# Overlap of the last MLP double's down products with the first chunk's gate stage, with new chore pacing and reload positions

A Trainium2 kernel in Tile, reviewed for correctness before it was run.

## The reference

~~~python
import math
import jax, jax.numpy as jnp
from jax import lax
import numpy as np
D_MODEL = 1024
BATCH = 1
SEQ = 512
DEPTH = 1
DEC_BATCH = 1
DEC_SEQ = 1024
PAST_LEN = 128
HEAD_DIM = 64
N_Q_HEADS = 8
N_KV_HEADS = 2
GROUP = N_Q_HEADS // N_KV_HEADS
ATTN_W = N_Q_HEADS * HEAD_DIM
KV_W = N_KV_HEADS * HEAD_DIM
POOL_WINDOWS = (2, 4, 8, 16)
POOL_CH = 128
POOL_W = POOL_CH * len(POOL_WINDOWS)
MIX_W = ATTN_W + POOL_W
IN_W = ATTN_W + 2 * KV_W + POOL_W
D_FF = 4 * D_MODEL
PLE_DIM = 256
GRID_W = 64
ROPE_THETA = 10000.0
ROPE_PAIRS = HEAD_DIM // 4
Q_BLOCK = 128
EPS = 1e-6
kernel_name = "hybrid_gqa_pool_encoder"
def _rmsnorm(x, g):
    xf = x.astype(jnp.float32)
    y = xf * lax.rsqrt(jnp.mean(xf * xf, axis=-1, keepdims=True) + EPS)
    return (y * g.astype(jnp.float32)).astype(x.dtype)
def _grid_angles(T):
    rows = T // GRID_W
    row = jnp.repeat(jnp.arange(rows, dtype=jnp.float32), GRID_W)
    col = jnp.tile(jnp.arange(GRID_W, dtype=jnp.float32), rows)
    inv_freq = ROPE_THETA ** (-jnp.arange(ROPE_PAIRS, dtype=jnp.float32) / ROPE_PAIRS)
    return row[:, None] * inv_freq[None, :], col[:, None] * inv_freq[None, :]
def _rope_half(x, ang):
    x1, x2 = x[..., :ROPE_PAIRS], x[..., ROPE_PAIRS:]
    c = jnp.cos(ang)[None, :, None, :]
    s = jnp.sin(ang)[None, :, None, :]
    return jnp.concatenate([x1 * c - x2 * s, x2 * c + x1 * s], axis=-1)
def _axial_rope(x, ang_row, ang_col):
    xf = x.astype(jnp.float32)
    half = HEAD_DIM // 2
    y = jnp.concatenate([_rope_half(xf[..., :half], ang_row),
                         _rope_half(xf[..., half:], ang_col)], axis=-1)
    return y.astype(x.dtype)
def _attention(q, k, v, q_g, k_g):
    B, T = q.shape[0], q.shape[1]
    ang_row, ang_col = _grid_angles(T)
    q = _axial_rope(_rmsnorm(q, q_g), ang_row, ang_col)
    k = _axial_rope(_rmsnorm(k, k_g), ang_row, ang_col)
    scale = 1.0 / math.sqrt(HEAD_DIM)
    nb = T // Q_BLOCK
    qb = q.reshape(B, nb, Q_BLOCK, N_KV_HEADS, GROUP, HEAD_DIM).transpose(1, 0, 2, 3, 4, 5)
    def block(qi):
        s = jnp.einsum('bqkgd,bskd->bkgqs', qi, k).astype(jnp.float32) * scale
        p = jax.nn.softmax(s, axis=-1).astype(v.dtype)
        return jnp.einsum('bkgqs,bskd->bqkgd', p, v)
    o = lax.map(block, qb)
    return o.transpose(1, 0, 2, 3, 4, 5).reshape(B, T, ATTN_W)
def _pool_mixer(u, w_pool, pool_scale):
    B, T, C = u.shape
    uf = u.astype(jnp.float32)
    cs = jnp.concatenate([jnp.zeros((B, 1, C), jnp.float32), jnp.cumsum(uf, axis=1)], axis=1)
    t = jnp.arange(T)
    outs = []
    for g, w in enumerate(POOL_WINDOWS):
        half = w // 2
        lo = jnp.clip(t - half, 0, T)
        hi = jnp.clip(t + half, 0, T)
        csg = cs[:, :, g * POOL_CH:(g + 1) * POOL_CH]
        win_sum = jnp.take(csg, hi, axis=1) - jnp.take(csg, lo, axis=1)
        mean = win_sum / (hi - lo).astype(jnp.float32)[None, :, None]
        outs.append(mean - uf[:, :, g * POOL_CH:(g + 1) * POOL_CH])
    d = jnp.stack(outs, axis=2).astype(u.dtype)
    y = jnp.einsum('btgc,gcd->btgd', d, w_pool).reshape(B, T, C)
    return y * pool_scale
def _layer(h, p_i, norm_mix_g, w_in, q_norm_g, k_norm_g, w_pool, pool_scale, w_out,
           norm_mlp_g, w_up, w_down, norm_ple_g, w_ple_gate, w_ple_proj):
    B, T, _ = h.shape
    a = _rmsnorm(h, norm_mix_g)
    z = a @ w_in
    q = z[..., :ATTN_W].reshape(B, T, N_Q_HEADS, HEAD_DIM)
    k = z[..., ATTN_W:ATTN_W + KV_W].reshape(B, T, N_KV_HEADS, HEAD_DIM)
    v = z[..., ATTN_W + KV_W:ATTN_W + 2 * KV_W].reshape(B, T, N_KV_HEADS, HEAD_DIM)
    u = z[..., ATTN_W + 2 * KV_W:]
    o_attn = _attention(q, k, v, q_norm_g, k_norm_g)
    o_pool = _pool_mixer(u, w_pool, pool_scale)
    h = h + jnp.concatenate([o_attn, o_pool], axis=-1) @ w_out
    m = _rmsnorm(h, norm_mlp_g)
    h = h + jnp.square(jax.nn.relu(m @ w_up)) @ w_down
    gate = jax.nn.sigmoid((_rmsnorm(h, norm_ple_g) @ w_ple_gate).astype(jnp.float32)).astype(h.dtype)
    h = h + gate * (p_i @ w_ple_proj)
    return h
def _trunk(x, p, norm_mix_g, w_in, q_norm_g, k_norm_g, w_pool, pool_scale, w_out,
           norm_mlp_g, w_up, w_down, norm_ple_g, w_ple_gate, w_ple_proj, final_norm_g):
    h = x
    for i in range(DEPTH):
        h = _layer(h, p[i], norm_mix_g[i], w_in[i], q_norm_g[i], k_norm_g[i], w_pool[i],
                   pool_scale[i], w_out[i], norm_mlp_g[i], w_up[i], w_down[i],
                   norm_ple_g[i], w_ple_gate[i], w_ple_proj[i])
    return _rmsnorm(h, final_norm_g)
def setup_inputs(seed: int = 0) -> dict:
    key = jax.random.key(seed)
    ks = jax.random.split(key, 20)
    f32 = jnp.float32
    def nrm(k, shape, scale):
        return jax.random.normal(k, shape, f32) * scale
    def gain(k, shape):
        return 1.0 + 0.05 * jax.random.normal(k, shape, f32)
    return {
        "x_prompt": nrm(ks[0], (BATCH, SEQ, D_MODEL), 1.0),
        "x_sample": nrm(ks[1], (DEC_BATCH, DEC_SEQ, D_MODEL), 1.0),
        "p_prompt": nrm(ks[2], (DEPTH, BATCH, SEQ, PLE_DIM), 1.0),
        "p_sample": nrm(ks[3], (DEPTH, DEC_BATCH, DEC_SEQ, PLE_DIM), 1.0),
        "norm_mix_g": gain(ks[4], (DEPTH, D_MODEL)),
        "w_in": nrm(ks[5], (DEPTH, D_MODEL, IN_W), D_MODEL ** -0.5),
        "q_norm_g": gain(ks[6], (DEPTH, HEAD_DIM)),
        "k_norm_g": gain(ks[7], (DEPTH, HEAD_DIM)),
        "w_pool": nrm(ks[8], (DEPTH, len(POOL_WINDOWS), POOL_CH, POOL_CH), POOL_CH ** -0.5),
        "pool_scale": gain(ks[9], (DEPTH, POOL_W)),
        "w_out": nrm(ks[10], (DEPTH, MIX_W, D_MODEL), MIX_W ** -0.5),
        "norm_mlp_g": gain(ks[11], (DEPTH, D_MODEL)),
        "w_up": nrm(ks[12], (DEPTH, D_MODEL, D_FF), D_MODEL ** -0.5),
        "w_down": nrm(ks[13], (DEPTH, D_FF, D_MODEL), D_FF ** -0.5),
        "norm_ple_g": gain(ks[14], (DEPTH, D_MODEL)),
        "w_ple_gate": nrm(ks[15], (DEPTH, D_MODEL, D_MODEL), D_MODEL ** -0.5),
        "w_ple_proj": nrm(ks[16], (DEPTH, PLE_DIM, D_MODEL), PLE_DIM ** -0.5),
        "final_norm_g": gain(ks[17], (D_MODEL,)),
    }
def reference(x_prompt, x_sample, p_prompt, p_sample, norm_mix_g, w_in, q_norm_g, k_norm_g,
              w_pool, pool_scale, w_out, norm_mlp_g, w_up, w_down, norm_ple_g, w_ple_gate,
              w_ple_proj, final_norm_g):
    y_prompt = _trunk(x_prompt, p_prompt, norm_mix_g, w_in, q_norm_g, k_norm_g, w_pool, pool_scale,
                      w_out, norm_mlp_g, w_up, w_down, norm_ple_g, w_ple_gate, w_ple_proj, final_norm_g)
    y_sample = _trunk(x_sample, p_sample, norm_mix_g, w_in, q_norm_g, k_norm_g, w_pool, pool_scale,
                      w_out, norm_mlp_g, w_up, w_down, norm_ple_g, w_ple_gate, w_ple_proj, final_norm_g)
    return (y_prompt, y_sample)
_drawn_inputs = setup_inputs
def setup_inputs(seed=0):
    import zlib
    import numpy as np
    out = dict(_drawn_inputs(seed))
    spreads = {}
    factors = {'q_norm_g': 8.0, 'k_norm_g': 8.0, 'norm_ple_g': 24.969}
    for name, (base, spread) in spreads.items():
        noise = np.random.default_rng([zlib.crc32(name.encode()), seed]).standard_normal(out[name].shape)
        drawn = base * np.exp(spread * noise) if base else spread * noise
        out[name] = __import__('jax').numpy.asarray(drawn.astype(out[name].dtype))
    for name, factor in factors.items():
        out[name] = (out[name] * factor).astype(out[name].dtype)
    return out
~~~

## The kernel before

This version passed the check below.

Parts that the change does not touch are left out, as marked.

~~~python
import math
from collections import deque
from contextlib import ExitStack
import concourse.bass as bass
import concourse.tile as tile
from concourse import mybir
from concourse._compat import with_exitstack
F32 = mybir.dt.float32
F32R = mybir.dt.float32r
AF = mybir.ActivationFunctionType
ALU = mybir.AluOpType
AX = mybir.AxisListType
PSUM = bass.MemoryType.PSUM
DRAM = bass.MemoryType.DRAM
NOSYNC = mybir.DependencyInfo(mybir.DependencyClass.NoSync, mybir.DependencyReason.DATA)
P = 128
D = 1024
KD = D // P
EPS = 1e-6
NQ, NKV, HD = 8, 2, 64
NH = NQ + NKV
WINDOWS = (2, 4, 8, 16)
PAD = 8
SEQS = ((0, 4), (4, 8))
NT = 12
NF = 32
CH = 512
SLOT = 2 * (CH + 2 * PAD)
NSLOT = 49
@with_exitstack
def encoder_layer(ctx, tc, xT, xn, xr, pT, w1, w2, w_pool, w_out, w_up, w_down, w_gate, w_proj,
                  g_mix, g_ple, g_mlp, g_fin, q_g, k_g, p_scale, cs, edge, ident, y_out):
    nc = tc.nc
    last_pe = [None]
    ve, sc, gp, sy = nc.vector, nc.scalar, nc.gpsimd, nc.sync
    class pe:
# ... lines 37 to 42 left out
    def load(dst, src):
        ins = sy.dma_start(dst, src).ins
        if last_pe[0] is not None:
            tc.add_manual_dep(ins, last_pe[0].name, NOSYNC, reason="not before its turn")
    def as32(ap):
        return ap.bitcast(F32)
    def flat(ap):
        return as32(ap).rearrange("p a b -> p (a b)" if len(ap.shape) == 3 else "p a b c -> p (a b c)")
    const = ctx.enter_context(tc.tile_pool(name="const", bufs=1))
    small = ctx.enter_context(tc.tile_pool(name="small", bufs=4))
    slots = ctx.enter_context(tc.tile_pool(name="slots", bufs=NSLOT))
    dram = ctx.enter_context(tc.tile_pool(name="dram", bufs=1, space=DRAM))
    pst = ctx.enter_context(tc.tile_pool(name="pst", bufs=2, space=PSUM))
    eng = mybir.EngineType
    ctx.enter_context(tc.manual_schedule(engines={eng.PE, eng.Activation, eng.DVE, eng.Pool}))
    def slot(shape, dt, name):
        n = math.prod(shape[1:])
        full = slots.tile([P, SLOT], dt, tag="s", name=name)
        v = full[:, 0:n]
        if len(shape) == 3:
            v = v.rearrange("p (a b) -> p a b", a=shape[1])
        elif len(shape) == 4:
            v = v.rearrange("p (a b c) -> p a b c", a=shape[1], b=shape[2])
        return v
    def tp_ps(name):
        return pst.tile([P, CH], F32, tag="tp", name=name)
    def psum_tags(side="left", **tags):
        pool = tc.alloc_tile_pool(name="ps_" + "_".join(tags), bufs=1, space=PSUM, side=side, reuse_waits="tile")
        def get(tag, name):
            return pool.tile([P, tags[tag][0] * CH], F32, tag=tag, name=name, bufs=tags[tag][1])
        return get, pool.release
    mhalf = const.tile([P, NH], F32, name="mhalf")
    gp.memset(mhalf, -0.5)
    def rstd_of(ss, eps, name, n=1):
        r = small.tile([P, NH], F32, tag="rstd", name=name, bufs=6)
        gp.tensor_scalar(r[:, :n], ss[:, :n], eps, None, op0=ALU.add)
        gp.tensor_tensor(r[:, :n], r[:, :n], mhalf[:, :n], op=ALU.pow)
        return r
    def three(a, b):
        return ((a[0], b[0]), (a[0], b[1]), (a[1], b[0]))
    qs_d = [dram.tile([P, NQ * P], F32, name=f"qs_d{t}") for t in range(NT)]
    yT_d = [[dram.tile([P, D], F32, name=f"yT_d{c}_{g}") for g in range(4)] for c in range(3)]
    ps, ps_free = psum_tags(z=(3, 2))
    xt, W1, W2 = {}, {}, {}
    def load_x(t, parts=(slice(0, KD),)):
# ... lines 88 to 101 left out
    def stat_x(t, nat):
        ss = small.tile([P, 1], F32, tag="ss", name=f"ssx{t}")
# ... lines 104 to 107 left out
    gmix_sb = const.tile([P, KD], F32, name="gmix_sb")
# ... lines 109 to 138 left out
    for t, x in ((0, x0), (1, x1)):
        load(x[:, tail], xT[t][:, tail])
        raws.append(load_w(2 + t))
    split_x(0, x0, head)
    split_w(0, raws[0])
# ... lines 144 to 148 left out
    for k in range(3, KD):
        if k + 1 < KD:
            raws.append(load_w(k + 1))
        split_w(k, raws[k])
    n0, n1 = load_xn(0), load_xn(1)
# ... lines 154 to 156 left out
    id_sb = const.tile([P, P], F32, name="id_sb")
    load(id_sb, ident)
    gple_sb = const.tile([P, KD], F32, name="gple_sb")
    load(gple_sb, g_ple)
    gmlp_sb = const.tile([P, KD], F32, name="gmlp_sb")
    load(gmlp_sb, g_mlp)
    gfin_sb = const.tile([P, KD], F32, name="gfin_sb")
    load(gfin_sb, g_fin)
    ones_sb = const.tile([P, P], F32R, name="ones_sb")
    gp.memset(as32(ones_sb), 1.0)
    gp.tensor_scalar(ones_sb, as32(ones_sb), 1.0, 1.0, op0=ALU.mult, op1=ALU.mult)
    psc_sb = const.tile([P, 4], F32, name="psc_sb")
    load(psc_sb, p_scale)
    edge_sb = const.tile([P, 4, 2 * PAD], F32, name="edge_sb")
# ... lines 171 to 174 left out
    for nm, g in (("q", q_g), ("k", k_g)):
        graw = small.tile([P, HD], F32, tag="graw", name=f"g{nm}", bufs=2)
        load(graw, g)
        if nm == "k":
            gp.tensor_scalar(graw, graw, 8.0, None, op0=ALU.mult)
        tb = slot([P, 2, 8, HD], F32, f"tab{nm}")
        for i in range(2):
# ... lines 182 to 190 left out
    def mm_k(t, k):
        if k == 0:
            zs[t] = ps("z", f"z{t}")
        z = zs[t]
        hi = [(i, j, 0) for j in range(3) for i in range(2)] if k == 0 and t < 2 else [(i, j, 0) for i in range(2) for j in range(3)]
# ... lines 196 to 213 left out
    def evac(t, s):
# ... lines 215 to 232 left out
        hs = small.tile([P, NH], F32, tag="hs", name=f"hs{t}", bufs=2)
# ... lines 234 to 271 left out
    def turn_qk(t):
# ... lines 273 to 282 left out
        kh, kl = (x[:, :, b * P:(b + 1) * P] for x in ks[c])
        for e, (h, _) in enumerate(swap):
            sc.copy(qs[h, e], qp[h])
        sc.copy(kh, kpv)
        for e, (h, l) in enumerate(swap):
            ve.tensor_tensor(qs[l, e], qp[h], as32(qs[h, e]), op=ALU.subtract)
        ve.tensor_tensor(kl, kpv, as32(kh), op=ALU.subtract)
# ... lines 290 to 294 left out
    def pool_window(c, g):
# ... lines 296 to 302 left out
        yield
        while 2 * h < w:
            lo, hi = lo + h, hi - h
            e.tensor_tensor(oth[:, lo:hi], cur[:, lo - h:hi - h], cur[:, lo + h:hi + h], op=ALU.add)
# ... lines 307 to 319 left out
        e.tensor_tensor(dhl[:, 1], dd, as32(dhl[:, 0]), op=ALU.subtract)
        products.append((clock[0], c, g, dhl))
    products, windows, clock = [], deque(), [0]
    def pool_step():
        while windows:
            try:
                return next(windows[0])
            except StopIteration:
                windows.popleft()
                return
    def pool_product(c, g, dhl):
        py = tp_ps(f"py{c}{g}")
        for i, (w_, d_) in enumerate(three([w[:, g, :] for w in wp], [dhl[:, 0], dhl[:, 1]])):
            pe.matmul(py, w_, d_, start=i == 0, stop=i == 2)
        y = slot([P, 2, CH], F32R, f"y{c}{g}")
# ... lines 335 to 342 left out
    WO = {}
# ... lines 344 to 351 left out
    class Unit:
        def __init__(self, s, t, g):
# ... lines 354 to 357 left out
            self.sums = small.tile([P, 4, 2], F32, tag="sums", name=f"sums{self.id}", bufs=3)
            self.pr, self.S = {}, {}
            self.o = None
            self.pt = {}
        def score(self, j, tag="s"):
            hq, nch = self.g * 4 + j, self.nc
            S = ps(tag, f"S{self.id}{j}") if tag == "s" else tp_ps(f"S{self.id}{j}")
# ... lines 365 to 368 left out
            nm = small.tile([P, 1], F32, tag="nm", name=f"nm{self.id}{j}")
# ... lines 370 to 378 left out
        def norm(self, j):
            rr = small.tile([P, 1], F32, tag="rr", name=f"rr{self.id}{j}")
# ... lines 381 to 432 left out
    cat, yb, ready = {}, {}, []
    chores = deque()
    def wait(n):
        for _ in range(n):
            yield
    def step(n=1):
        while n and chores:
            try:
                next(chores[0])
                n -= 1
            except StopIteration:
                chores.popleft()
    def rsqrt_rows(parts, w, name):
        n = w // P
        ss = tp_ps(f"ss{name}")
        for b in range(n):
            for i, part in enumerate(parts):
                pe.matmul(ss[:, b:b + 1], part[:, b * P:(b + 1) * P], as32(ones_sb[:, 0:1]),
                          start=i == 0, stop=i == len(parts) - 1)
        r = small.tile([P, 4], F32, tag="rs", name=f"rs{name}", bufs=2)
        ve.tensor_scalar(r[:, :n], ss[:, :n], 1.0 / D, EPS, op0=ALU.mult, op1=ALU.add)
        gp.tensor_tensor(r[:, :n], r[:, :n], mhalf[:, :n], op=ALU.pow)
        spread = [P, n, P]
        if len(parts) > 1:
            dg = slot([P, w], F32, f"dg{name}")
            ve.tensor_tensor(dg.rearrange("p (a b) -> p a b", a=n), id_sb.unsqueeze(1).to_broadcast(spread),
# ... lines 459 to 462 left out
        rh = small.tile([P, 2, 4], F32R, tag="rh", name=f"rh{name}", bufs=2)
# ... lines 464 to 475 left out
    w_d = [dram.tile([P, CH], F32, name=f"w_d{c}") for c in range(3)]
    def lagged(pairs):
        late = None
        for first, second in pairs:
            first()
# ... lines 481 to 485 left out
    def make_m(c, et, el):
        A, B = slice(0, HF), slice(HF, CH)
        acc = slot([P, 2, CH], F32, f"sqm{c}")
        def squares_of(b, m):
            for i in range(2):
                sq = slot([P, 2, CH], F32, f"sqm{c}{b}{i}")
                for h in range(2):
                    out = sq[:, h] if b + i + h else acc[:, 0]
                    yield ((lambda i=i, h=h, out=out: sc.activation(out, m[i][:, h], AF.Square)),
                           (lambda out=out, first=b + i + h == 0: None if first else
                            et.tensor_tensor(acc[:, 0], acc[:, 0], out, op=ALU.add)))
        for b in range(2):
# ... lines 498 to 543 left out
    TOK = {"1": slice(0, CH // 2), "2": slice(CH // 2, CH)}
# ... lines 545 to 560 left out
    def lower_from(c, nm, e):
        H = HS[c]
# ... lines 563 to 603 left out
    HF = CH // 2
    ORDER = (1, 6, 2, 5, 7, 3, 4)
    mo_d = [{i: [dram.tile([P, 4, HF], F32, name=f"mo_d{c}_{i}{j}") for j in range(2)] for i in ORDER} for c in range(3)]
# ... lines 607 to 610 left out
    h_d = {c: [dram.tile([P, 2, CH], F32, name=f"h_d{c}_{a}") for a in range(4)] for c in range(3)}
    away = set()
    def spill(c):
# ... lines 614 to 617 left out
        yield
    def load_h(c, a, src=None):
        hT.setdefault(c, {})[a] = slot([P, 2, CH], F32, f"h{c}{a}")
        load(hT[c][a], xr[c, a] if src is None else src)
        if src is not None:
            away.discard(c)
    def pool_out(c):
        st = {}
        def piece(d, q):
            def go():
                h = hT[c][d // 2][:, d % 2]
                if q == 0:
                    st[d] = (ps if prompt[0] else acc_ps)("pp" if prompt[0] else "acc", f"pp{c}{d}")
                    if d % 2 == 0 and d < KD - 2:
                        load_h(c, d // 2 + 1)
                for g in (2 * q, 2 * q + 1):
                    ws = [w[:, d * P:(d + 1) * P] for w in WO[4 + g]]
                    for i, (w_, y_) in enumerate(three(ws, [yb[c][g][:, 0], yb[c][g][:, 1]])):
                        pe.matmul(st[d], w_, y_, start=g == 0 and i == 0, stop=g == 3 and i == 2)
                if q == 1:
# ... lines 638 to 643 left out
    def heads_out(p):
        c, sl = p // 2, slice(p % 2 * 2 * P, (p % 2 + 1) * 2 * P)
        def piece(d):
            def go():
                assert c not in away
                h = hT[c][d // 2][:, d % 2, sl]
                po = (ps("pp", f"po{p}{d}") if prompt[0] else ps("s", f"po{p}{d}") if ending[0] and (p == 4 or d % 2)
                      else acc_ps("acc", f"po{p}{d}"))[:, 0:2 * P]
                for k in range(4):
                    ws = [w[:, d * P:(d + 1) * P] for w in WO[k]]
                    for i, (w_, x_) in enumerate(three(ws, [x[:, k, :] for x in cat[p]])):
                        pe.matmul(po, w_, x_, start=k == 0 and i == 0, stop=k == 3 and i == 2)
                ve.tensor_tensor(h, po, h, op=ALU.add)
                if d == KD - 1 and p % 2:
                    chores.append(spill(c))
                    if c == 0:
                        chores.append(make_m(0, gp, gp))
            return go
        return [piece(d) for d in range(KD)]
    class Pair:
# ... lines 664 to 714 left out
        def product(self, i, out, fresh=True):
            w, m = self.w.pop(i), MO[self.c, i]
            for k in range(4):
                ws_ = [w[:, j, k * P:(k + 1) * P] for j in range(2)]
                for j, (w_, m_) in enumerate(three(ws_, [x[:, k, :] for x in m])):
                    pe.matmul(out, w_, m_, start=fresh and k == 0 and j == 0, stop=k == 3 and j == 2,
                              skip_group_check=not fresh)
        def down(self, a):
            pd = ps(f"d{a % 2}", f"pd{self.id}{a}")
            for e in range(2):
                d = 2 * a + e
                for f in range(2):
                    ws_ = [w[:, d * P:(d + 1) * P] for w in self.wd[f]]
                    for i, (w_, x_) in enumerate(three(ws_, [self.r[f][:, 0], self.r[f][:, 1]])):
                        pe.matmul(pd[:, e * CH:(e + 1) * CH], w_, x_, start=f == 0 and i == 0, stop=f == 1 and i == 2)
            h = hT[self.c][a]
            ve.tensor_tensor(h, pd.rearrange("p (a b) -> p a b", a=2), h, op=ALU.add)
        def run(self, between, after):
            A, B = slice(0, HF), slice(HF, CH)
# ... lines 734 to 738 left out
            def bank(tag, nm):
                return (tp_ps(f"{nm}{self.id}") if tag == "tp" else ps(tag, f"{nm}{self.id}"))[:, 0:HF]
            x = bank("tp", "px")
            self.product(1, x)
# ... lines 743 to 773 left out
            after(4)
            for i, x in enumerate((c1, c2)):
                ve.tensor_tensor(self.r[i][:, 1], x, as32(self.r[i][:, 0]), op=ALU.subtract)
            between(3)
        def run7(self, c1, c2, flush, after):
            A, B = slice(0, HF), slice(HF, CH)
            u = slot([P, 4, HF], F32, f"u{self.id}")
            t, u2, u4 = u[:, 0], u[:, 1], u[:, 2]
            def bank(tag, nm):
                return (tp_ps(f"{nm}{self.id}") if tag == "tp" else ps(tag, f"{nm}{self.id}"))[:, 0:HF]
            x = bank("tp", "px")
            self.product(1, x)
            flush()
            sc.copy(t, x)
            after(1)
            y = bank("u", "py")
            self.product(6, y)
            flush()
            ve.tensor_tensor(u2, y, t, op=ALU.add)
            after(6)
            self.product(2, x, False)
            flush()
            sc.activation(c1[:, A], x, AF.Relu)
            sc.activation(c1[:, A], c1[:, A], AF.Square)
            after(2)
            z = bank("tp", "pz")
            self.product(5, z)
            flush()
            ve.tensor_tensor(u4, z, u2, op=ALU.add)
            after(5)
            q = bank("u", "pq")
            self.product(7, q)
            flush()
            ve.tensor_tensor(c2[:, B], q, u4, op=ALU.add)
            after(7)
            self.product(3, z, False)
            flush()
            ve.tensor_tensor(c1[:, B], z, u2, op=ALU.add)
            sc.activation(c1[:, B], c1[:, B], AF.Relu)
            sc.activation(c1[:, B], c1[:, B], AF.Square)
            after(3)
            self.product(4, q, False)
            flush()
            ve.tensor_tensor(c2[:, A], q, u2, op=ALU.add)
            sc.activation(c2, c2, AF.Relu)
            sc.activation(c2, c2, AF.Square)
            after(4)
    class Double:
# ... lines 822 to 830 left out
        def begin(self):
            self.X = [slot([P, 2, CH], F32, f"c{self.id}{i}") for i in range(2)]
        def weights(self):
            e11, e21, e12, e22 = self.E[0, 0], self.E[0, 1], self.E[1, 0], self.E[1, 1]
            s = [slot([P, 2, CH], F32, f"vs{self.id}{i}") for i in range(1)]
# ... lines 836 to 845 left out
            at = 0
            for i in DOWN:
                if i == 5:
                    s.append(slot([P, 2, CH], F32, f"vs{self.id}1"))
                src = {1: e11, 5: s[0], 2: e12, 3: s[0], 7: e21, 6: s[-1], 4: e22}[i]
                self.v[i] = []
                for p in range(2):
                    t = slot([P, 2, CH], F32R, f"v{self.id}_{i}{p}")
                    self.v[i].append(t)
                    sc.copy(t[:, 0], src[:, p])
                    gp.tensor_tensor(t[:, 1], src[:, p], as32(t[:, 0]), op=ALU.subtract)
                    for what in AT.get(at, ()):
                        total(*what)
                    at += 1
                    yield
        def inputs(self):
            A, B = slice(0, HF), slice(HF, CH)
            X1, X2 = self.X
            b11, b12, b21, b22 = X1[:, :, A], X1[:, :, B], X2[:, :, A], X2[:, :, B]
            diffs = {1: (b11, b12, b11), 3: (b12, b22, b12), 7: (b11, b22, b11), 6: (b21, b21, b11)}
            for i, x in ((1, b11), (5, b11), (2, b21), (3, b22), (7, b12), (6, b11), (4, b21)):
                t = self.t7[i] = slot([P, 2, 2, HF], F32R, f"ta{self.id}_{i}")
                sc.copy(t[:, 0], x)
                ve.tensor_tensor(t[:, 1], x, as32(t[:, 0]), op=ALU.subtract)
                yield
                if i in diffs:
                    out, y, z = diffs[i]
                    ve.tensor_tensor(out, y, z, op=ALU.subtract)
                yield
        def down(self, i):
            if i in (1, 5, 6, 7):
                pd = ps(f"d{bank_of[self.id, i]}", f"pd{self.id}{i}")
                if i != 6:
                    self.pd[{1: 2, 5: 3, 7: 4}[i]] = pd
            else:
                pd = self.pd.pop(i)
            w, x = self.v.pop(i), self.t7.pop(i)
            fresh = i in (1, 5, 6, 7)
            for j in range(4):
                for p in range(2):
                    ws_ = [w[p][:, k, j * P:(j + 1) * P] for k in range(2)]
                    for k, (w_, x_) in enumerate(three(ws_, [x[:, k, p] for k in range(2)])):
                        pe.matmul(pd[:, j * HF:(j + 1) * HF], w_, x_, start=fresh and p == 0 and k == 0 and j % 2 == 0,
                                  stop=p == 1 and k == 2, skip_group_check=True)
            def out():
                h = HS[self.c][{1: "u", 6: "u", 2: "11", 5: "22", 7: "22", 3: "12", 4: "21"}[i]]
                if i == 1 and self.m == 0:
                    sc.copy(h, pd)
                else:
                    ve.tensor_tensor(h, pd, h, op=ALU.add)
            return out
    NG = NF // 2
    KEPT = range(1, 16)
    SUMS = {1: ve, 2: ve, 3: ve, 4: ve}
    AT = {0: ((1, 0),), 1: ((1, 1),), 2: ((2, 0),), 3: ((2, 1),), 4: ((4, 0),), 5: ((4, 1),), 6: ((3, 0),), 7: ((3, 1),)}
    HS = {}
    LEADS, STEPS = (4, 3), (0, 2)
    UP, DOWN = (1, 6, 2, 5, 7, 3, 4), (1, 5, 2, 3, 7, 6, 4)
    LOADS = {3: (0, 0), 6: (0, 1), 8: (1, 1), 10: (1, 0)}
    doubles = [Double(c, m) for c in (1, 2) for m in range(NG // 2)]
    bank_of = {(db.id, i): (n + k) % 2 for n, db in enumerate(doubles) for k, i in enumerate(DOWN)}
    kept_d = {(g, i): dram.tile([P, D], F32, name=f"kept_d{g}_{i}") for g in KEPT for i in UP}
    pairs = [Pair(c, g) for c in range(3) for g in range(NG)]
    def kept(pr):
        return pr.c > 0 and pr.g in KEPT
    def stream():
        def ahead(n):
            if n < len(pairs) and not kept(pairs[n]):
                pairs[n].load_up()
        for n, pr in enumerate(pairs):
            if kept(pr):
                for i, k in enumerate(UP):
                    pr.fetch(k)
                    if i == 3:
                        ahead(n + 1)
                    yield
                continue
            for i, _ in enumerate(pr.feed()):
                if i == 3 and 0 < n:
                    ahead(n + 1)
                yield
    feeding = stream()
    def stream_down(kind):
        for db in doubles:
            yield from getattr(db, kind)()
    weights, inputs = stream_down("weights"), stream_down("inputs")
    unit = Unit(0, 0, 0)
    first = {(10, 6): [lambda: load_q(0)],
             (10, 7): [lambda: load_wo(4), lambda: load_wo(5)],
             (11, 0): [lambda: load_wo(6), lambda: load_wo(7)],
             (11, 1): [lambda: unit.score(0, "tp")],
             (11, 2): [lambda: split_wo(4, gp)],
             (11, 3): [lambda: unit.soften(0), lambda: split_wo(5, ve)],
             (11, 4): [lambda: load_pool(0), lambda: load_h(0, 0), lambda: unit.norm(0), lambda: split_wo(6, ve)],
             (11, 5): [lambda: unit.score(1, "tp"), lambda: split_wo(7, ve)],
             (11, 6): [lambda: load_q(1)]}
    start_chunk(0)
    for k in range(KD - 2):
        mm_k(0, k)
        mm_k(1, k)
    mm_k(0, KD - 2)
    mm_k(0, KD - 1)
# ... lines 948 to 988 left out
    if products:
        pool_product(*products.pop(0)[1:])
    ps_free()
    acc_ps, acc_free = psum_tags("right", acc=(1, 2))
    ps, ps_free = psum_tags(s=(1, 2), pp=(1, 2))
    units = [(s, t, g) for s in range(2) for t in range(SEQS[s][0], sum(SEQS[s])) for g in range(NKV)]
    first_sample = 4 * NKV * SEQS[0][1]
# ... lines 996 to 999 left out
    for i in range(5):
        extras[6 + i] = lambda: next(last_rotary, None)
    extras[8] = also(lambda: turn_qk(NT - 2), extras[8])
    pools = [pool_out(c) for c in range(3)]
    for c in range(2):
        pools[c][11] = also(pools[c][11], lambda c=c: load_pool(c + 1), lambda c=c: load_h(c + 1, 0))
    def wo_in(k):
        if k:
# ... lines 1008 to 1015 left out
    cur, last = unit, (unit, 1)
    fill.popleft()()
    for at in range(2, 4 * len(units) + 6):
        idx, j = divmod(at, 4)
        if j == 0:
            cur = Unit(*units[idx]) if idx < len(units) else None
            if cur and cur.g == 0 and cur.t + 1 < NT:
                load_q(cur.t + 1)
        ending[0] = at > 4 * len(units)
        if at == first_sample:
            prompt[0] = False
            ps_free()
            ps, ps_free = psum_tags(s=(2, 2))
        if at == 82:
            for a in range(4):
                load_h(2, a, h_d[2][a])
        if at == 96:
            pairs[0].load_up()
# ... lines 1034 to 1061 left out
        for _ in range(n):
            if fill and (len(fill) > 10 or at < 84 or at >= 4 * len(units)):
                fill.popleft()()
        fill.extend(ready)
        ready.clear()
        lag = fresh
        last = (cur, j) if cur else None
        if at in extras:
            extras[at]()
        if at > 3:
# ... lines 1072 to 1077 left out
            if took or at > 54 or at % 2:
                step()
    for un_ in done:
        un_.finish()
# ... lines 1082 to 1090 left out
    pairs[1].load_up()
    while fill:
        fill.popleft()()
        step(2)
        if len(fill) % 2 == 0 and len(fill) < 8:
            next(feeding)
    ps_free()
    acc_free()
    ps, ps_free = psum_tags(d0=(2, 1), d1=(2, 1), u=(1, 2))
    WG, WP, gin = {}, {}, {}
    def load_g(q, j):
# ... lines 1102 to 1123 left out
    def split_pp(c, e):
# ... lines 1125 to 1127 left out
        e.tensor_tensor(pp[1], raw, as32(pp[0]), op=ALU.subtract)
    def gate_in(c, a, high=None, hs=range(2)):
        if (c, a) not in gin:
            gin[c, a] = [slot([P, 2, CH], F32R, f"hg{c}{a}_{i}") for i in range(2)]
# ... lines 1132 to 1145 left out
    hl_d = [[dram.tile([P, 2, CH], F32, name=f"hl_d{c}_{a}") for a in range(4)] for c in range(2)]
    def finishing(c):
        acc = slot([P, 2, CH], F32, f"sqg{c}")
        for a in range(4):
            h = hT[c][a]
            for e in range(2):
                ve.tensor_tensor(h[:, e], h[:, e], ws[c], op=ALU.mult)
                yield
            sy.dma_start(hl_d[c][a], h)
            sq = slot([P, 2, CH], F32, f"sqg{c}{a}") if a else acc
            sc.activation(sq, h, AF.Square)
# ... lines 1157 to 1171 left out
    def finishing_from(c):
        acc = slot([P, 2, CH], F32, f"sqg{c}")
        for nm in ("11", "21", "12", "22"):
            yield from lower_from(c, nm, gp)
            for a in range(2):
                t = quarters(HS[c][nm][:, a * CH:(a + 1) * CH])
                sy.dma_start(hl_d[c][2 * (int(nm[0]) - 1) + a][:, :, TOK[nm[1]]], t)
            yield from square_from(c, nm, acc)
        yield from wait(6)
        yield from spread_g(c, acc)
    hg_d = [[dram.tile([P, D], F32, name=f"hg_d{a}{i}") for i in range(2)] for a in range(4)]
# ... lines 1183 to 1186 left out
    def first_weights():
# ... lines 1188 to 1197 left out
        split_pp(0, ve)
    before, pending = None, deque()
    for n, pair in enumerate(pairs):
        c, g = pair.c, pair.g
        raising = late = None
        if c == 0 and g == 0:
            load_ms(c)
            late_h = raise_h(c)
        if g == 1:
# ... lines 1207 to 1210 left out
            else:
                chores.append(invert(c))
        if (c, g) == (1, 1):
            load_ms(0)
            chores.append(finishing(0))
        if g == 2 and c:
            chores.append(invert(c))
        if (c, g) == (2, 2):
            load_ms(1)
            chores.append(finishing_from(1))
        if g == 1 and c < 2:
            chores.append(make_m(c + 1, ve, gp))
        splits = iter(()) if c else pair.split_down()
        def between(i):
            if n == 0:
                load_h(0, i, h_d[0][i])
            if n == 1:
                next(late_h)
                next(late_h)
            if before:
                before.down(i)
            if i == 1 and n + 1 < NG:
                pairs[n + 1].load_down()
        def flush():
            while pending:
                pending.popleft()()
        def after(i):
            next(feeding, None)
            next(splits, None)
            if raising:
                next(raising, None)
            if g == NG - 1 and c < 2:
                load_mo(c + 1, i)
            if c:
                db, last_db = double, double_before
                k = UP.index(i) + 7 * (g % 2)
                if k in LOADS:
                    db.load(*LOADS[k])
                if last_db or k >= 14 - LEADS[0]:
                    next(weights)
                if last_db or k >= 15 - LEADS[1]:
                    next(inputs)
                if n == NG:
                    if k % 2 == 0:
                        before.down(k // 2)
                elif last_db and k % 2:
                    pending.append(last_db.down(DOWN[k // 2]))
            if n == len(pairs) - 1:
                if i == 1:
                    chores.append(first_weights())
                if i in (5, 7, 3, 4):
                    load_in(0, (5, 7, 3, 4).index(i))
            if c == 0:
                step()
            else:
                step(STEPS[k % 2])
        if c:
            if g % 2 == 0:
                at = (n - NG) // 2
                double, double_before = doubles[at], doubles[at - 1] if at else None
                double.begin()
            pair.run7(double.X[0][:, g % 2], double.X[1][:, g % 2], flush, after)
        else:
            pair.run(between, after)
        for _ in splits:
            pass
        for _ in raising or ():
            pass
        before = pair
    for a in range(4):
        load_h(0, a, hl_d[0][a])
    for k, i in enumerate(DOWN):
        pending.append(double.down(i))
        for _ in range(2):
            next(weights, None)
            next(inputs, None)
        if len(pending) > 1:
            pending.popleft()()
        step(2)
    while pending:
        pending.popleft()()
    while chores:
        step()
    ps_free()
    ps, ps_free = psum_tags(g=(1, 6))
    def gate(c, o, w, d, sq):
        cols, tok = slice(d * P, (d + 1) * P), slice(o, o + w)
        a, e = divmod(d, 2)
        pj = ps("g", f"pj{c}{o}{d}")[:, :w]
        for k in range(2):
            ws = [x[:, cols] for x in WP[k]]
            for i, (w_, x_) in enumerate(three(ws, [x[:, k, tok] for x in gin[c, "p"]])):
                pe.matmul(pj, w_, x_, start=k == 0 and i == 0, stop=k == 1 and i == 2)
        step()
        pg = ps("g", f"pg{c}{o}{d}")[:, :w]
        hooks = () if c == 1 and d == KD - 1 or c == 2 and o == 0 else (2, 5) if c == 1 else (3,)
        if c == 0 and d % 2 == 0 and d < KD - 2:
            for j in range(2):
                load_g(d // 2 + 1, j)
        splits = split_g(d + 2, (gp, ve)[d % 2]) if c == 0 and d < KD - 2 else iter(())
        for k in range(KD):
            ws = [x[:, k, :] for x in WG[d]]
            for i, (w_, x_) in enumerate(three(ws, [x[:, k % 2, tok] for x in gin[c, k // 2]])):
                pe.matmul(pg, w_, x_, start=k == 0 and i == 0, stop=k == KD - 1 and i == 2)
            if k in hooks:
                step()
            if k % 2 == 0:
                next(splits, None)
            elif c < 2 and d == KD - 1:
                del gin[c, k // 2]
                gate_in(c + 1, k // 2)
        if d == 0:
            while c not in bcs:
                step()
        s = slot([P, w], F32, f"s{c}{o}{d}")
        h = res(c, d, tok)
        ve.tensor_tensor(s, pg, bcs[c][:, tok], op=ALU.mult)
        sc.activation(s, s, AF.Sigmoid)
        ve.tensor_tensor(s, pj, s, op=ALU.mult)
        ve.tensor_tensor(h, h, s, op=ALU.add)
        sc.activation(s, h, AF.Square)
        if o:
            sc.activation(h, h, AF.Copy, scale=gfin_sb[:, d:d + 1])
        if d == 0 or o and d == KD - 1:
            sq.append(s)
        else:
            gp.tensor_tensor(sq[0], sq[0], s, op=ALU.add)
    def finish(c, o, w, sq):
        tok = slice(o, o + w)
        if not o:
            yield from wait((3, 2, 3)[c])
        bc = yield from rsqrt_rows(sq, w, f"f{c}{o}")
        if o:
            for a, part in ((0, slice(0, 1)), (0, slice(1, 2)), (1, slice(0, 2)), (2, slice(0, 2)), (3, slice(0, 2))):
                h = res(c, 2 * a + part.start, tok, 2)[:, 0:part.stop - part.start]
                ve.tensor_tensor(h, h, bc.unsqueeze(1).to_broadcast([P, part.stop - part.start, w]), op=ALU.mult)
                sy.dma_start(y_out[c, a][:, part, tok], h)
            return
        r = slot([P, w], F32, f"fr{c}{o}")
        sc.copy(r, bc)
        for a in range(4):
            for e in range(2):
                h = res(c, 2 * a + e, tok)
                ve.scalar_tensor_tensor(h, h, gfin_sb[:, 2 * a + e:2 * a + e + 1], r, op0=ALU.mult, op1=ALU.mult)
            sy.dma_start(y_out[c, a][:, :, tok], hT[c][a][:, :, tok] if c < 2 else res(c, 2 * a, tok, 2))
            yield
    groups = ((0, 0, CH), (1, 0, CH), (2, 0, CH // 2), (2, CH // 2, CH // 2))
    for c, o, w in groups:
        sq = []
        for d in range(KD):
            if c == 0 and d == 0:
                load_ms(2)
                chores.append(stat_h(2, ve))
            if d == 4 and c < 2:
                load_pp(c + 1)
            if c == 0 and d == 6:
                for a in range(4):
                    load_h(1, a, hl_d[1][a])
            if c < 2 and d == KD - 1:
                split_pp(c + 1, ve)
            gate(c, o, w, d, sq)
        chores.append(finish(c, o, w, sq))
    while chores:
        step()
    ps_free()
_OUTS = [((3, 4, P, 2, CH), "float32")]
def _unlayout(y):
    y = y.transpose(0, 4, 1, 3, 2).reshape(1, NT * P, D)
    return y[:, :512], y[:, 512:]
def _layout(inputs):
    import numpy as np
    f = {k: np.asarray(v) for k, v in inputs.items()}
    x = np.concatenate([f["x_prompt"][0], f["x_sample"][0]], 0)
    p = np.concatenate([f["p_prompt"][0, 0], f["p_sample"][0, 0]], 0)
    def tiles_T(a):
        return a.reshape(NT, P, a.shape[1] // P, P).transpose(0, 3, 2, 1)
    perm = np.concatenate([np.arange(0, 16), np.arange(32, 48), np.arange(16, 32), np.arange(48, 64)])
    w = f["w_in"][0]
    cols = np.concatenate([h_ * HD + perm for h_ in range(NH)] + [np.arange(NH * HD, 1280)])
    w = w[:, cols].reshape(KD, P, 1280)
    def rows(g):
        return np.broadcast_to(g, (P, g.shape[-1]))
    pos = np.arange(1024)
    inv = np.float32(10000.0) ** (-np.arange(16, dtype=np.float32) / np.float32(16))
    ang = np.concatenate([(pos // 64).astype(np.float32)[:, None] * inv,
                          (pos % 64).astype(np.float32)[:, None] * inv], 1)
    cs = np.stack([np.cos(ang), np.sin(ang)]).astype(np.float32)
    cs = cs.reshape(2, 8, P, 32).transpose(2, 0, 1, 3)
    edge = np.ones((4, 2 * PAD), np.float32)
    for g, win in enumerate(WINDOWS):
        half = win // 2
        for i in range(half):
            edge[g, i] = np.float32(win) / np.float32(i + half)
            edge[g, PAD + i] = np.float32(win) / np.float32(win - i)
    edge = np.broadcast_to(edge, (P, 4, 2 * PAD))
    return {
        "xT": tiles_T(x), "xn": x, "xr": x.reshape(3, CH, 4, 2, P).transpose(0, 2, 4, 3, 1),
        "pT": p.reshape(3, CH, 2, P).transpose(0, 3, 2, 1),
        "w1": w[:, :, :1024], "w2": w[:, :, 1024:].reshape(4, 2, P, 256).transpose(0, 2, 1, 3),
        "w_pool": f["w_pool"][0].transpose(1, 0, 2),
        "w_out": f["w_out"][0],
# ... lines 1412 to 1419 left out
def kernel(**inputs):
# ... lines 1421 to 1427 left out
    for name, a in _layout(inputs).items():
        a = _np.ascontiguousarray(a)
        arrays[f"in_{name}_dram"] = a
        args.append(nc.dram_tensor(f"in_{name}_dram", a.shape, _mybir.dt.from_np(a.dtype), kind="ExternalInput").ap())
    for i, (shape, dtype) in enumerate(_OUTS):
        dt = _mybir.dt.from_np(_np.dtype(dtype))
        args.append(nc.dram_tensor(f"out_{i}_dram", shape, dt, kind="ExternalOutput").ap())
# ... lines 1435 to 1439 left out
~~~

## The change

The separate drain after the MLP loop is removed, and the last `Double`'s seven down products are issued one per output block, in front of the first seven `gate` calls of chunk 0. During that stretch the gate takes its PSUM tiles from the MLP stage's `u` banks, and it moves to the six-bank `g` pool at block 7. Chores advance one step after every up product instead of two after every second one. The residual reloads are spread out so that the gate's weights and the double's operands fit in SBUF together.

~~~diff
--- before.py
+++ after.py
@@ -898,9 +898,9 @@
     KEPT = range(1, 16)
     SUMS = {1: ve, 2: ve, 3: ve, 4: ve}
     AT = {0: ((1, 0),), 1: ((1, 1),), 2: ((2, 0),), 3: ((2, 1),), 4: ((4, 0),), 5: ((4, 1),), 6: ((3, 0),), 7: ((3, 1),)}
     HS = {}
-    LEADS, STEPS = (4, 3), (0, 2)
+    LEADS, STEPS = (4, 3), (1, 1)
     UP, DOWN = (1, 6, 2, 5, 7, 3, 4), (1, 5, 2, 3, 7, 6, 4)
     LOADS = {3: (0, 0), 6: (0, 1), 8: (1, 1), 10: (1, 0)}
     doubles = [Double(c, m) for c in (1, 2) for m in range(NG // 2)]
     bank_of = {(db.id, i): (n + k) % 2 for n, db in enumerate(doubles) for k, i in enumerate(DOWN)}
@@ -1276,34 +1276,18 @@
             pass
         for _ in raising or ():
             pass
         before = pair
-    for a in range(4):
-        load_h(0, a, hl_d[0][a])
-    for k, i in enumerate(DOWN):
-        pending.append(double.down(i))
-        for _ in range(2):
-            next(weights, None)
-            next(inputs, None)
-        if len(pending) > 1:
-            pending.popleft()()
-        step(2)
-    while pending:
-        pending.popleft()()
-    while chores:
-        step()
-    ps_free()
-    ps, ps_free = psum_tags(g=(1, 6))
     def gate(c, o, w, d, sq):
         cols, tok = slice(d * P, (d + 1) * P), slice(o, o + w)
         a, e = divmod(d, 2)
-        pj = ps("g", f"pj{c}{o}{d}")[:, :w]
+        pj = ps(gtag[0], f"pj{c}{o}{d}")[:, :w]
         for k in range(2):
             ws = [x[:, cols] for x in WP[k]]
             for i, (w_, x_) in enumerate(three(ws, [x[:, k, tok] for x in gin[c, "p"]])):
                 pe.matmul(pj, w_, x_, start=k == 0 and i == 0, stop=k == 1 and i == 2)
         step()
-        pg = ps("g", f"pg{c}{o}{d}")[:, :w]
+        pg = ps(gtag[0], f"pg{c}{o}{d}")[:, :w]
         hooks = () if c == 1 and d == KD - 1 or c == 2 and o == 0 else (2, 5) if c == 1 else (3,)
         if c == 0 and d % 2 == 0 and d < KD - 2:
             for j in range(2):
                 load_g(d // 2 + 1, j)
@@ -1353,18 +1337,35 @@
                 h = res(c, 2 * a + e, tok)
                 ve.scalar_tensor_tensor(h, h, gfin_sb[:, 2 * a + e:2 * a + e + 1], r, op0=ALU.mult, op1=ALU.mult)
             sy.dma_start(y_out[c, a][:, :, tok], hT[c][a][:, :, tok] if c < 2 else res(c, 2 * a, tok, 2))
             yield
+    gtag = ['u']
+    load_h(0, 0, hl_d[0][0])
+    while chores:
+        step()
     groups = ((0, 0, CH), (1, 0, CH), (2, 0, CH // 2), (2, CH // 2, CH // 2))
     for c, o, w in groups:
         sq = []
         for d in range(KD):
-            if c == 0 and d == 0:
+            if c == 0 and d == 7:
+                flush()
+                ps_free()
+                ps, ps_free = psum_tags(g=(1, 6))
+                gtag[0] = "g"
                 load_ms(2)
                 chores.append(stat_h(2, ve))
+            if c == 0 and d < 7:
+                pending.append(double.down(DOWN[d]))
+                if d % 2 == 0 and d:
+                    load_h(0, d // 2, hl_d[0][d // 2])
+                for _ in range(2):
+                    next(weights, None)
+                    next(inputs, None)
+                if len(pending) > 1:
+                    pending.popleft()()
             if d == 4 and c < 2:
                 load_pp(c + 1)
-            if c == 0 and d == 6:
+            if c == 1 and d == 0:
                 for a in range(4):
                     load_h(1, a, hl_d[1][a])
             if c < 2 and d == KD - 1:
                 split_pp(c + 1, ve)
~~~

## The check

The check is the build for the chip, then a run in the instruction-level simulator with its race detector on. The run must end, and the outputs must be finite and agree with the reference within bounds. The ways it can end:

A. it passes
B. a data race: two accesses to the same memory (SBUF, PSUM or DRAM) that nothing orders, a PSUM bank conflict among them
C. a semaphore race: a wait that different increments can meet, or an increment or clear that is not ordered with a wait and can change what the wait sees
D. deadlock or hang: instructions wait on each other for ever, whether the build finds the cycle, the simulator stops, or the run times out
E. NaN or inf turns up in an output or on the way
F. wrong values: finite, but they differ from the reference by more than the check allows
G. a read of memory that was never written or still holds another tile's data, or an access out of bounds
H. the build refuses the kernel: no space, an operand or instruction that the hardware rules do not allow, or a check of the builder such as low-precision accumulation
I. the chip stops the program with an error

## The review, before the run

**Order of the moved products (safe).** Weights enter the tail four yields ahead and inputs two. `down(DOWN[d])` needs 2d+2 and 2d+1 yields, and it has 4+2d and 2+2d. The `pending` lag is unchanged: the `out` of 1 is issued at d=1, before `down(2)` accumulates on the same tile, and the `out` of 5 at d=2, before `down(3)`. The last `out` (product 4) is issued by `flush()` at d=7, before `ps_free()` and before `stat_h(2, ve)` is queued. HS[2] is therefore complete when it is lowered.

**PSUM (safe).** `tp` 2 + `d0` 2 + `d1` 2 + `u` 2 is eight banks, which is all that the Trainium skill's PSUM page gives. One gate takes two `u` tiles, and DVE reads both before the next gate's first matmul in code order, so the rotation cannot lock. The new `g` pool is created after the last use of `d0`, `d1` and `u`. `ps` and `gtag[0]` are looked up at call time.

**Chores.** They are drained before the group loop, so `bcs[0]` and the `hl_d` stores exist. `stat_h(2)` now starts at (0,7). It gets 2 steps there, 21 in chunk 1's first seven gates and 1 before chunk 2's `gate_in`, 24 in all, where it used to get about 38. If its lowering needs more, `gate_in(2, a)` splits values that are not yet lowered. Several yields per quarter over four quarters probably fit, but the slack is gone.

**Residual of chunk 1 (least trusted).** At c=0, d=7 the gate still runs `del gin[c, k // 2]` followed by `gate_in(c + 1, k // 2)`, which builds `gin[1, a]`. Only chunk 0 has its split inputs spilled, because `hg_d` has one set. `finishing_from(1)` sends the lowered h to `hl_d[1]` and keeps no visible copy. So `gate_in(1, a)` must read `hT[1][a]`, and that is why the old code reloaded it at (0,6), one gate earlier. The reload now sits at `if c == 1 and d == 0`, after all four `gate_in(1, ·)` calls.

The name `hT[1][a]` then still denotes the tile from the attention stage that was spilled to `h_d[1]`. `away` guards only `heads_out`. No error is raised in Python unless a hidden line removes the entry. The late read makes `gate_in` an accessor of those four old tiles, and a tile's release waits for all its accessors. Four of the 49 slots are therefore held from attention through the whole MLP.

**Slot budget.** Each slot is 1056 fp32 = 4224 bytes, so 49 slots take 206,976 bytes of the roughly 208 KiB usable, and the pool cannot grow.

The MLP stage alone needs HS 5, `MO` 14, several `X`, E, `v` and `t7` tiles, the up weights, and chore scratch. That is close to the limit without four stuck slots.

The new overlap is tight as well. A rough count at c=0, d=4:
- `WG` for blocks 0 to 6, high and low: 14, all resident because chunks 1 and 2 reuse them
- raw gate weights: 2
- `hT[0]`: 3
- `gin[0]`: 8, plus `p`: 2
- `WP`: 4
- `bcs`: 1
- HS[2] with `u`: 5
- `v`: 4 and `t7`: 2
- `s` and `sq`: 2
- the `load_pp(1)` raw tile: 1

That is 48 of 49, not counting the last double's `X` tiles. With four stale tiles it is 52.

PE, ACT, DVE and Pool keep program order. A first write that waits for a slot that only a later instruction on the same engine frees can never proceed, and the build reports that as a deadlock. If the slots happened to suffice, `gin[1]` would hold h from before the MLP, and chunk 1's gate would be finite but wrong. If `gate_in` does not read `hT`, the overlap alone might just fit.

**Other points.** `hl_d[0]` and `hl_d[1]` are written before they are read, and Tile tracks DRAM tiles. Shapes, dtypes and arithmetic are unchanged. No hand-written semaphores exist.

Chances: A 0.13, B 0.02, C 0.01, D 0.55, E 0.02, F 0.16, G 0.05, H 0.05, I 0.01.

Forecast: D

## The result

The version deadlocked.

~~~text
DeadlockException: Deadlock detected!
Tile s102_19175 (needed by I-19176, InstTensorTensor from kernel.py::1311) is waiting for a slot of tag 's' of pool 'slots' (bufs=49); all of that tag's slots are held by H211_14547, H212_14548, H221_14549, H222_14546, H2u_14558, bcs0_11676, h00_18392, h01_18599, h02_18766, h03_18928, h10_19047, h11_19049, h12_19051, h13_19053, hg10_0_18997, hg10_1_18998, hg11_0_19010, hg11_1_19011, hg12_0_19022, hg12_1_19023, hg13_0_19034, hg13_1_19035, pp1_0_18977, pp1_1_18978, s000_18487, s100_19091, sqg2_18988, sqh221_19157, w2_18975, wg0_0_18185, wg0_1_18186, wg1_0_18340, wg1_1_18341, wg2_0_18460, wg2_1_1 [cut]
Tile pj105_19270 (needed by I-19271, InstMatmult from kernel.py::39) is waiting for a slot of tag 'g' of pool 'ps_g' (bufs=6); all of that tag's slots are held by pg102_19147, pg103_19191, pg104_19235, pj102_19139, pj103_19182, pj104_19227.
If the tiles on a line above must be live at the same time, raise bufs= for their tag or give some of them another tag.
  line 1436, in kernel: with _tile.TileContext(nc) as tc:
~~~

## The repair

A later version passed the same check. Against the failing version:

~~~diff
--- before.py
+++ after.py
@@ -1281,19 +1281,19 @@
         cols, tok = slice(d * P, (d + 1) * P), slice(o, o + w)
         a, e = divmod(d, 2)
         pj = ps(gtag[0], f"pj{c}{o}{d}")[:, :w]
         for k in range(2):
             ws = [x[:, cols] for x in WP[k]]
             for i, (w_, x_) in enumerate(three(ws, [x[:, k, tok] for x in gin[c, "p"]])):
                 pe.matmul(pj, w_, x_, start=k == 0 and i == 0, stop=k == 1 and i == 2)
         step()
         pg = ps(gtag[0], f"pg{c}{o}{d}")[:, :w]
-        hooks = () if c == 1 and d == KD - 1 or c == 2 and o == 0 else (2, 5) if c == 1 else (3,)
+        hooks = () if c == 1 and d == KD - 1 or c == 2 and o == 0 else (1, 2, 4, 5, 6) if c == 1 else (3,)
         if c == 0 and d % 2 == 0 and d < KD - 2:
             for j in range(2):
                 load_g(d // 2 + 1, j)
         splits = split_g(d + 2, (gp, ve)[d % 2]) if c == 0 and d < KD - 2 else iter(())
         for k in range(KD):
             ws = [x[:, k, :] for x in WG[d]]
             for i, (w_, x_) in enumerate(three(ws, [x[:, k % 2, tok] for x in gin[c, k // 2]])):
                 pe.matmul(pg, w_, x_, start=k == 0 and i == 0, stop=k == KD - 1 and i == 2)
             if k in hooks:
@@ -1358,25 +1358,25 @@
                 if d % 2 == 0 and d:
                     load_h(0, d // 2, hl_d[0][d // 2])
                 for _ in range(2):
                     next(weights, None)
                     next(inputs, None)
                 if len(pending) > 1:
                     pending.popleft()()
             if d == 4 and c < 2:
                 load_pp(c + 1)
-            if c == 1 and d == 0:
+            if c == 0 and d == 7:
                 for a in range(4):
                     load_h(1, a, hl_d[1][a])
             if c < 2 and d == KD - 1:
                 split_pp(c + 1, ve)
             gate(c, o, w, d, sq)
-        chores.append(finish(c, o, w, sq))
+        chores.insert(0, finish(c, o, w, sq))
     while chores:
         step()
     ps_free()
 _OUTS = [((3, 4, P, 2, CH), "float32")]
 def _unlayout(y):
     y = y.transpose(0, 4, 1, 3, 2).reshape(1, NT * P, D)
     return y[:, :512], y[:, 512:]
 def _layout(inputs):
     import numpy as np
~~~

## Which parts matter

Each of these was run through the same check:

- only the part of the repair at lines 1290 to 1290 (from `hooks = () if c == 1 and d == KD - 1 or c == 2 and o == 0 else (2, 5) `) of the failing version: gave wrong values ("output 0 (1, 512, 1024): relative error 3.902e-06 (under 2e-2 is asked for); farthest at (0, 92, 428): 0.4454232454299927 for 0.44563543796539307 / output 1 (1, 1024, 1024): relative error 1.609e-01 (under 2e-2 is asked for); farthest at (0, 354, 518): -2.2264771461486816 for 0.4026733636856079")
- only the part of the repair at lines 1367 to 1367 (from `if c == 1 and d == 0:`) of the failing version: deadlocked, as before
- only the part of the repair at lines 1373 to 1373 (from `chores.append(finish(c, o, w, sq))`) of the failing version: gave wrong values ("output 0 (1, 512, 1024): relative error 3.902e-06 (under 2e-2 is asked for); farthest at (0, 92, 428): 0.4454232454299927 for 0.44563543796539307 / output 1 (1, 1024, 1024): relative error 2.096e-01 (under 2e-2 is asked for); farthest at (0, 354, 518): -2.2264771461486816 for 0.4026733636856079")
- the repair without its part at lines 1290 to 1290 (from `hooks = () if c == 1 and d == KD - 1 or c == 2 and o == 0 else (2, 5) `) of the failing version: gave wrong values ("output 0 (1, 512, 1024): relative error 3.902e-06 (under 2e-2 is asked for); farthest at (0, 92, 428): 0.4454232454299927 for 0.44563543796539307 / output 1 (1, 1024, 1024): relative error 1.343e-01 (under 2e-2 is asked for); farthest at (0, 972, 305): -4.235330104827881 for -1.6474052667617798")
- the repair without its part at lines 1367 to 1367 (from `if c == 1 and d == 0:`) of the failing version: gave wrong values ("output 0 (1, 512, 1024): relative error 3.902e-06 (under 2e-2 is asked for); farthest at (0, 92, 428): 0.4454232454299927 for 0.44563543796539307 / output 1 (1, 1024, 1024): relative error 1.609e-01 (under 2e-2 is asked for); farthest at (0, 354, 518): -2.2264771461486816 for 0.4026733636856079")
- the repair without its part at lines 1373 to 1373 (from `chores.append(finish(c, o, w, sq))`) of the failing version: passed the check

## Why

**The two waiters.** Line 1311 is `ve.tensor_tensor(s, pg, bcs[c][:, tok], op=ALU.mult)`, the first write of `s{c}{o}{d}`. `s102` therefore belongs to `gate` with c=1, o=0, d=2. `pj105` is the PSUM tile of (1,5). PE has run three gates ahead, and `pg102` cannot be freed because its reader is the stuck line 1311. The PSUM line is a consequence.

**Who holds the slots.** Ahead of wg, the list names 29 tiles:
- HS[2]: 5
- `bcs0`: 1
- `h00` to `h03`: 4
- `h10` to `h13`: 4
- `hg1*`: 8
- `pp1`: 2
- `s000` and `s100`: 2
- `sqg2`, `sqh221`, `w2`: 3

The list is cut. Sixteen `WG` tiles and four `WP` tiles would make 49 exactly.

**Code order.** `step` serves only `chores[0]`. The change queues `stat_h(2, ve)` at (0,7) instead of (0,0), and `chores.append(finish(c, o, w, sq))` puts `finish(0)` behind it. Steps before `s102`:
- (0,7) gives 2, and (1,0), (1,1), (1,2) give 3 each, 11 in all.
- The passing version gave 16 in chunk 0 and then 9, so 25.

After 11 steps `stat_h(2)` is unfinished. Its five HS tiles, its accumulator and the scratch `sqh221` are live. `finish(0)` has not taken a step.

`finish(0)` is what last uses `s000` (in `rsqrt_rows`) and `h00` to `h03` (the `scalar_tensor_tensor` lines and the stores). The waiter, line 1311 of (1,2), is first in code order. The instructions that free these holders come later on DVE and PE, which keep program order under `manual_schedule`. DVE waits for a slot while the work that would free one stands behind that wait.

**What the parts show.** Either of two edits alone removes the deadlock:
- `chores.insert(0, ...)` lets `finish(0)` go first.
- The hooks `(1, 2, 4, 5, 6)` give 6 steps per gate, so 20 before `s102`.

Moving the `load_h(1, a)` reload alone leaves the deadlock "as before".

**Two value faults appear once the deadlock is gone.** With the reload still at (1,0), output 1 is wrong with its farthest point at row 354, which is chunk 1. `gate_in(1, ·)` runs at (0,7), and `hg10_0_18997` to `hg13_1_19035` are numbered before `h10_19047`. The split therefore preceded the reload.

With the reload and the insert but the old hooks, the farthest point is row 972, which is chunk 2. `finish(0)` then takes steps from `stat_h(2)`, which had only 24 before `gate_in(2, ·)`.

If the error is a norm ratio, the figures fit two separate faults: 0.1609² + 0.1343² = 0.2096², the insert-only figure.

**The cure.** Hooks plus the moved reload pass; the insert is not needed. The hooks cure the deadlock by giving `stat_h(2)` and the `finish(0)` behind it more steps before chunk 1's new tiles; which slots that frees in time is not shown. The reload cures a separate fault.

**Not settled:** why `bcs0` is still held (no `bcs1` is listed, so one tile may serve two chunks); the cut tail of the list; how many steps `stat_h(2)` needs; which old data `gate_in(1, ·)` read; and whether the 24 steps fall short without the insert.

## On a chip

The build finds the deadlock and stops, so no program reaches a chip. The wait has no way out in the code's order, so it is not merely the checker's objection: the Trainium skill's "Debugging Trainium Hangs" names an unsatisfiable set of dependencies as a cause of kernel hangs. The late reload behind it would, by the simulator runs, give wrong numbers; no chip run is shown.

## The review in hindsight

The forecast of D was right, and it rested on the budget of 49 slots and on engines that keep program order. The cause it gave was not the one.

"Four of the 49 slots are therefore held from attention through the whole MLP" is not settled by the message: the only `h1` tiles listed are `h10_19047` and its neighbours, the newly loaded ones, but the late readers at (0,7) come before (1,2) in code order, so older tiles could have been released by then. Moving the reload, which takes those late readers away, still deadlocked, so such tiles are not what the deadlock hangs on.

The slot count was made at c=0, d=4, which the build got past. The block that stuck was (1,2).

The review did count the chores, "2 steps there, 21 in chunk 1's first seven gates and 1", but used the sum only for `gate_in(2, ·)`. It did not ask when `finish(0)` would run. `next(chores[0])` together with `chores.append(finish(c, o, w, sq))` shows it queued behind `stat_h(2)`. Stopping the count at each gate gives 11 steps at (1,2), with `h00` to `h03`, `s000` and HS[2] all alive.

Of its two value suspicions, the late reload was confirmed in every run that got past the deadlock with it in place. The short lowering fits the run with the insert, the moved reload and the old hooks; without the insert it was not tested.

## What to carry to other kernels

When a background job moves later in a first-in-first-out work queue, the work queued behind it can move later too, and with it the release of the buffers that work frees. Count the steps granted up to each new allocation, and list the live tiles there, in the stage after the edit as well as in the edited one. When a reload moves, check that it still precedes its first reader in code order: here the name still resolved, and the result was finite and wrong. A deadlock can hide value faults, so recheck the values after clearing it.
